# A change to a kernel

A Trainium2 kernel in raw Bass. Each change is traced through the code before it is run; then its result is given, and at the end why.

## The inputs

From the reference program:

~~~python
D_MODEL = 1024
BATCH = 1
SEQ = 1024
DEPTH = 1
DEC_BATCH = 8
DEC_SEQ = 4
PAST_LEN = 1024
PAGE_SIZE = 128
HEAD_DIM = 64
NSA_HEADS = 8
NSA_GROUPS = 2
NSA_HPG = NSA_HEADS // NSA_GROUPS
RET_HEADS = 4
RET_DK = 64
RET_DV = 64
MEM_HEADS = 4
N_MEM = 256
CMP_BLK = 32
CMP_STRIDE = 16
CMP_HID = 256
SLC_BLK = 64
N_SEL = 16
WINDOW = 512
Q_BLK = 128
RET_CHUNK = 128
N_EXPERTS = 32
TOP_K = 4
D_FF = 1024
SWIGLU_LIMIT = 7.0
SWIGLU_ALPHA = 1.702
MOE_BLK = 128
EPS = 1e-6
NEG = -1e30
BIG = 1e9
ROPE_BASE = 10000.0
SLC_RATIO = SLC_BLK // CMP_STRIDE
CMP_OVL = CMP_BLK // CMP_STRIDE - 1
NSA_Q_COLS = NSA_HEADS * HEAD_DIM
NSA_KV_COLS = 2 * NSA_GROUPS * HEAD_DIM
NSA_GATE_COLS = 3 * NSA_HEADS
RET_QK_COLS = RET_HEADS * RET_DK
RET_V_COLS = RET_HEADS * RET_DV
MEM_Q_COLS = MEM_HEADS * HEAD_DIM
SPLIT_SIZES = (NSA_Q_COLS, NSA_KV_COLS, NSA_KV_COLS, NSA_KV_COLS, NSA_GATE_COLS,
               RET_QK_COLS, RET_QK_COLS, RET_V_COLS, RET_V_COLS, MEM_Q_COLS)
~~~

The reference program's inputs, by name, type and shape:

~~~text
x_prompt: float32 [1, 1024, 1024]
x_sample: float32 [8, 4, 1024]
mem_prompt: float32 [1, 256, 1024]
cache_cmp_kv: float32 [1, 80, 128, 2, 2, 64]
cache_slc_kv: float32 [1, 80, 128, 2, 2, 64]
cache_win_kv: float32 [1, 8, 512, 2, 2, 64]
state_ret: float32 [1, 8, 4, 64, 64]
cache_mem_kv: float32 [1, 8, 256, 2, 4, 64]
page_table: int32 [8, 8]
norm1_g: float32 [1, 1024]
w_in: float32 [1, 1024, 2584]
q_norm_g: float32 [1, 64]
k_norm_cmp_g: float32 [1, 64]
k_norm_slc_g: float32 [1, 64]
k_norm_win_g: float32 [1, 64]
cmp_pe_k: float32 [1, 32, 64]
cmp_w1_k: float32 [1, 2048, 256]
cmp_w2_k: float32 [1, 256, 64]
cmp_pe_v: float32 [1, 32, 64]
cmp_w1_v: float32 [1, 2048, 256]
cmp_w2_v: float32 [1, 256, 64]
ret_norm_g: float32 [1, 64]
mem_norm_g: float32 [1, 1024]
w_mem_kv: float32 [1, 1024, 512]
mem_q_norm_g: float32 [1, 64]
mem_k_norm_g: float32 [1, 64]
w_out: float32 [1, 1024, 1024]
norm2_g: float32 [1, 1024]
w_router: float32 [1, 1024, 32]
b_router: float32 [1, 32]
w_up: float32 [1, 32, 1024, 2048]
b_up: float32 [1, 32, 2048]
w_down: float32 [1, 32, 1024, 1024]
b_down: float32 [1, 32, 1024]
~~~

## The kernel

This version passes the check below. Parts that the changes do not touch are left out, as marked.

~~~python
import concourse.bass as bass
from concourse import mybir
from contextlib import ExitStack
ALU = mybir.AluOpType
ACT = mybir.ActivationFunctionType
AX = mybir.AxisListType
F32 = mybir.dt.float32
BF16 = mybir.dt.bfloat16
I32 = mybir.dt.int32
P = 128
D = 1024
KC = D // P
S = 1024
PT = S // P
DB, QS = 8, 4
SR = DB * QS
T = S + SR
NT = PT + 1
HD = 64
# ... lines 20 to 23 left out
CQ, CKC, CKS, CKW, CGT, CRQ, CRK, CRV, CRG, CMQ = 0, 512, 768, 1024, 1280, 1304, 1560, 1816, 2072, 2328
# ... lines 25 to 32 left out
NE, TOPK, FF = 32, 4, 1024
ALPHA, LIMIT = 1.702, 7.0
CAP = 176
# ... lines 36 to 40 left out
NG = -(-CAP // 32)
# ... lines 42 to 87 left out
    ds = np.zeros((P, 4, SR))
# ... lines 89 to 112 left out
    at, packed = {}, []
# ... lines 114 to 153 left out
def phase_project(nc, k):
    i, o, at, C = k.i, k.o, k.at, k.C
    NA = NT + MT
    REST = (IN - 2048) // 4
    SL = [(0, 512), (512, 512), (1024, 512), (1536, 512), (2048, 368), (2416, 168)]
# ... lines 159 to 161 left out
    with ExitStack() as ctx:
        sb = lambda n, s, d=F32: ctx.enter_context(nc.sbuf_tensor(n, s, d))
        ps = lambda n, s, d=F32: ctx.enter_context(nc.psum_tensor(n, s, d))
        sem = k.sem
# ... lines 166 to 196 left out
        s_sT, s_sTm, s_o, s_R = sem("ret_scores"), sem("ret_scores_masked"), sem("ret_out"), sem("ret_state_updated")
# ... lines 198 to 209 left out
        def _(sp):
# ... lines 211 to 215 left out
            def load_w(n):
                c0, cn = SL[n]
# ... lines 218 to 274 left out
            for j in range(2):
                last = NA - 1 if (NA - 1) % 2 == j else NA - 2
# ... lines 277 to 299 left out
        def _(pe):
# ... lines 301 to 332 left out
            def project_sample():
# ... lines 334 to 344 left out
                for c in range(KC):
                    for n in range(4):
                        c0 = 2048 + REST * n
# ... lines 348 to 413 left out
        def _(act):
# ... lines 415 to 441 left out
            def evict_sample():
# ... lines 443 to 453 left out
                for n in range(4):
                    c0 = 2048 + REST * n
# ... lines 456 to 510 left out
        def _(dve):
            n_dc = [0]
            def link(ins):
                n_dc[0] += 1
                ins.then_inc(s_dc, 1)
                dve.wait_ge(s_dc, n_dc[0])
# ... lines 517 to 529 left out
            def norm(t):
# ... lines 531 to 559 left out
                src = zz[:R, CRQ:CRQ + 512].rearrange("p (h x) -> p h x", x=32)
# ... lines 561 to 600 left out
def phase_compress(nc, k):
    i, o, at, C, B = k.i, k.o, k.at, k.C, k.B
# ... lines 603 to 605 left out
    with ExitStack() as ctx:
        sb = lambda n, s, d=F32: ctx.enter_context(nc.sbuf_tensor(n, s, d))
        ps = lambda n, s, d=F32: ctx.enter_context(nc.psum_tensor(n, s, d))
        sem = k.sem
# ... lines 610 to 636 left out
        s_t, s_te = sem("pairs_transposed"), [sem("pairs_evicted_dve"), sem("pairs_evicted_act")]
# ... lines 638 to 645 left out
        s_sg, s_rms, s_rrt, s_st, s_out, s_gt = (sem("silu_sigmoid"), sem("ret_mean_square"), sem("ret_root"), sem("state_updated"),
# ... lines 647 to 836 left out
        def _(dve):
            n_dc = [0]
            def link(ins):
                n_dc[0] += 1
                ins.then_inc(s_dc, 1)
                dve.wait_ge(s_dc, n_dc[0])
            parts = ((P, slice(0, PT), 0, 4 * PT), (SR, slice(PT, NT), 4 * PT, 4 * NT))
            def sample_operands():
# ... lines 845 to 849 left out
                for h in range(4):
                    last = nc.vector.tensor_tensor(vz[:, h], k.rvs[:, h * 64:h * 64 + 64].unsqueeze(1).broadcast_to([SR, DB, HD]),
# ... lines 852 to 868 left out
            def sample_state():
                dve.wait_ge(s_ro, 1)
                for a in range(2):
                    last = nc.vector.tensor_copy(k.oret[:SR, PT, :].rearrange("p (i a e) -> p a i e", i=2, a=2)[:, a], ret_o[a][:])
                last.then_inc(s_rc, 1)
                dve.wait_ge(s_rd, 1)
                for m in range(2):
                    f = st[:, m].rearrange("p b e -> p (b e)")
                    last = nc.vector.scalar_tensor_tensor(out=f, in0=f, scalar=C[:, at["decay"]][:, 2 + m:3 + m], in1=ret_d[m][:],
# ... lines 878 to 885 left out
            def gates():
                dve.wait_ge(s_sg, 2)
                dve.wait_ge(s_s, 16 * 3)
                for R, ts, a, b in parts:
                    hv = lambda x: x[:R, ts].rearrange("p t (h d) -> p (t h) d", d=64)
                    link(nc.vector.tensor_tensor(k.rg[:R, ts], k.rg[:R, ts], silu[:R, ts], ALU.mult))
                    last = nc.vector.tensor_tensor(hv(k.rg), hv(k.rg), gain[:R].unsqueeze(1).broadcast_to([R, b - a, HD]), ALU.mult)
# ... lines 893 to 934 left out
def phase_prompt(nc, k):
    i, o, at, C, B = k.i, k.o, k.at, k.C, k.B
    wide = lambda x: UNITS[x][1] >= 4 and UNITS[x][0] in ("L", "W")
    win = lambda qt: list(range(max(0, qt - 4), qt + 1))
    UNITS = []
# ... lines 940 to 965 left out
    NPT, LAG = 4, 2
# ... lines 967 to 971 left out
    with ExitStack() as ctx:
        sb = lambda n, s, d=F32: ctx.enter_context(nc.sbuf_tensor(n, s, d))
        ps = lambda n, s, d=F32: ctx.enter_context(nc.psum_tensor(n, s, d))
        sem = k.sem
# ... lines 976 to 979 left out
        spare = [t[:].rearrange("p t x -> p (t x)") for t in (k.rg, k.oret, k.rT)]
# ... lines 981 to 989 left out
        s_sc, s_nm, s_ex, s_p = sem("scores_done"), sem("neg_max_ready"), sem("exp_done"), sem("p_scaled")
        s_t, s_te = sem("p_transposed"), sem("pT_evicted")
        s_rt, s_re = sem("ret_transposed"), sem("ret_evicted")
        s_pv, s_o = sem("value_step_done"), sem("attn_out_copied")
# ... lines 994 to 1017 left out
        def _(pe):
            ident = C[:, at["ident"]]
            def scores(x):
# ... lines 1021 to 1031 left out
                elif kind == "M":
                    for h in range(4):
                        b = 64 * (h % 2)
                        c0 = 512 * (h % 2) + 256 * (h // 2)
# ... lines 1036 to 1063 left out
            def turn(y):
# ... lines 1065 to 1076 left out
                else:
                    p = pbuf(qt, c)
                    for n, (j, kt) in enumerate(part):
                        for g in range(G):
                            c0 = base(kind) + j * P
                            mm = nc.tensor.transpose(out[:, (2 * n + g) * P:(2 * n + g + 1) * P], p[:, g, c0:c0 + P], ident)
                mm.then_inc(s_t, 1)
            def values(y):
# ... lines 1085 to 1087 left out
                src = PTs[y % NPT]
# ... lines 1089 to 1131 left out
        def _(act):
            def exponentials(x):
# ... lines 1134 to 1141 left out
                if kind == "M":
                    if qt:
                        act.wait_ge(s_t, last_step[("M", qt - 1, 0)] + 1)
                    for h in range(4):
                        c0 = 512 * (h % 2) + 256 * (h // 2)
# ... lines 1147 to 1154 left out
                for g in range(G):
                    if wide(x) and g:
                        act.wait_ge(s_nm, ex_by[x])
                    src = sc[g][:, 0:w] if wide(x) else t[:, 512 * g:512 * g + w]
# ... lines 1159 to 1162 left out
            def evict(y):
                x, part = STEPS[y]
                kind = UNITS[x][0]
                w = NCMP if kind == "C" else P
                n = 512 if kind in ("C", "M") else 2 * P * len(part)
                act.wait_ge(s_t, y + 1)
                if y >= NPT:
                    act.wait_ge(s_pv, y - NPT + 1)
                nc.scalar.copy(PTs[y % NPT][:w, 0:n], ptp[y % 2][:w, 0:n]).then_inc(s_te, 1)
            for t in range(NT):
                act.wait_ge(s_rt, t + 1)
                src = op[t % 2][:, 0:2 * P].rearrange("p (m x) -> p m x", m=2)[:, :, :rows(t)]
# ... lines 1175 to 1185 left out
        def _(dve):
            n_dc = [0]
            def link(ins):
                n_dc[0] += 1
                ins.then_inc(s_dc, 1)
                dve.wait_ge(s_dc, n_dc[0])
# ... lines 1192 to 1237 left out
            def output(n):
# ... lines 1239 to 1243 left out
                else:
                    dve.wait_ge(s_pv, last_q[qt] + 1)
                    nc.vector.tensor_copy(k.mixT[:, 0:4, q], op[qt % 2][:].rearrange("p (c x) -> p c x", c=HPG)).then_inc(s_o, 1)
# ... lines 1247 to 1271 left out
def load_caches(eng, k, pool):
    for b in range(DB // 2):
        for pg in range(PAGES):
# ... lines 1275 to 1278 left out
            src = k.i["cache_slc_kv"][0, bass.ds(page, 1)].rearrange("o t k g d -> (o t) (k g d)")
            eng.dma_start(k.nat[:, b, pg, :], src).then_inc(k.s_cache_pool if pool else k.s_cache, 16)
        if not pool:
            w = k.i["cache_win_kv"][0, b].rearrange("(m p) k g d -> p m (k g d)", p=P)
            eng.dma_start(k.natw[:, b], w).then_inc(k.s_cache, 16)
def load_w_out(sp, k, half):
    wv = k.i["w_out"][0]
    c0 = slice(half * 512, half * 512 + 512)
    for c in range(4):
        for g in range(G):
            r0 = (4 * g + c) * HD
            sp.dma_start(k.w_out[half][64 * g:64 * g + 64, c, :], wv[r0:r0 + HD, c0]).then_inc(k.s_w_out[half], 16)
    sp.dma_start(k.w_out[half][:, 4:8, :], wv[512:1024, c0].rearrange("(c p) n -> p c n", p=P)).then_inc(k.s_w_out[half], 16)
def phase_sample(nc, k):
    i, o, at, C, B = k.i, k.o, k.at, k.C, k.B
    NB = DB // 2
    SL, NS, WN, NW, CM = 0, 1024, 1056, 1568, 1600
# ... lines 1296 to 1298 left out
    with ExitStack() as ctx:
        sb = lambda n, s, d=F32: ctx.enter_context(nc.sbuf_tensor(n, s, d))
        ps = lambda n, s, d=F32: ctx.enter_context(nc.psum_tensor(n, s, d))
        sem = k.sem
        nat, natw = k.nat, k.natw
# ... lines 1304 to 1317 left out
        gr, gm = sb("gate_rows", [P, 2, 3]), sb("gate_all", [P, 24])
# ... lines 1319 to 1322 left out
        s_t, s_te = sem("cache_transposed"), [sem("cacheT_evicted_dve"), sem("cacheT_evicted_act")]
# ... lines 1324 to 1329 left out
        def load_half(eng, c0, pages, semaphore):
            for b in range(NB):
                for pg in pages:
                    n = (NB + b) * PAGES + pg
                    page = eng.value_load(k.pages[0:1, n:n + 1], min_val=0, max_val=i["cache_slc_kv"].shape[1] - 1)
                    src = i["cache_slc_kv"][0, bass.ds(page, 1)].rearrange("o t k g d -> (o t) (k g d)")
                    eng.dma_start(nat[:, b, pg, c0:c0 + P], src[:, c0:c0 + P]).then_inc(semaphore[b], 16)
        def load_window_half(eng, c0, semaphore):
            for b in range(NB):
                w = i["cache_win_kv"][0, NB + b].rearrange("(m p) k g d -> p m (k g d)", p=P)
                eng.dma_start(natw[:, b, :, c0:c0 + P], w[:, :, c0:c0 + P]).then_inc(semaphore[b], 16)
# ... lines 1341 to 1365 left out
        def _(pe):
            ident = C[:, at["ident"]]
            four = range(4)
            def turn(ch):
# ... lines 1370 to 1375 left out
                for u in four:
# ... lines 1377 to 1380 left out
                    if n >= 3:
                        for e in range(2):
                            pe.wait_ge(s_te[e], evicted(n - 2, e))
                    for m in four:
                        if st == 2:
                            src = nat_m[2 * u + j][:, m % 2, (m // 2) * P:(m // 2 + 1) * P]
                        else:
                            src = nat[:, u, 4 * j + m, 0:P] if j < 2 else natw[:, u, m, 0:P]
                        mm = nc.tensor.transpose(tp[n % 3][:, m, :], src, ident)
                    mm.then_inc(s_t, 1)
            def score(ch):
                st, j = CHUNKS[ch]
                for e in range(2):
                    pe.wait_ge(s_te[e], evicted(4 * ch + 4, e))
# ... lines 1395 to 1416 left out
            def turn_p(st):
                pe.wait_ge(s_p, st + 1)
                for j in range(3):
                    c0 = (SL, SL + 512, WN)[j]
# ... lines 1421 to 1462 left out
            for e in range(2):
                pe.wait_ge(s_te[e], evicted(20, e))
# ... lines 1465 to 1493 left out
            for e in range(2):
                pe.wait_ge(s_te[e], evicted(32, e))
# ... lines 1496 to 1498 left out
        def evict_keys(eng, copy, ch, e):
            for u in range(4):
# ... lines 1501 to 1503 left out
                eng.wait_ge(s_t, n + 1)
                if ch >= 2:
                    eng.wait_ge(s_kb, ch - 1)
                copy(kT[:, ch % 2, u, :], tp[n % 3][:].rearrange("p a b -> p (a b)")).then_inc(s_te[e], 1)
        @block.scalar
        def _(act):
            def exponential(out, src, bias, total, n):
                act.wait_ge(s_nm, n)
                nc.scalar.activation(out, src, ACT.Exp, bias=bias, accum_out=total).then_inc(s_ex, 1)
# ... lines 1513 to 1532 left out
        def _(dve):
            n_dc = [0]
            def link(ins):
                n_dc[0] += 1
                ins.then_inc(s_dc, 1)
                dve.wait_ge(s_dc, n_dc[0])
# ... lines 1539 to 1585 left out
            def mix(st):
                dve.wait_ge(s_ot, 1 if st == 0 else 3)
                for g in range(G):
                    h = slice(64 * g, 64 * g + 64)
                    src = sW[h, 0:P].rearrange("p (b y c q) -> p b y c q", b=NB, y=2, q=QS)[:, :, g]
                    dst = k.mixT[h, 0:4, S + 16 * st:S + 16 * st + 16].rearrange("p c (b q) -> p b c q", q=QS)
                    last = nc.vector.tensor_copy(dst, src)
                last.then_inc(s_mix, 1)
# ... lines 1594 to 1596 left out
            for st in range(2):
                for g in range(G):
                    h = slice(64 * g, 64 * g + 64)
                    src = k.qT[h, :, S + 16 * st:S + 16 * st + 16].rearrange("p c (b q) -> p b c q", q=QS)
                    dst = Qf[h, st, :].rearrange("p (b y c q) -> p b y c q", b=NB, y=2, q=QS)[:, :, g]
                    nc.vector.tensor_copy(dst, src)
            for a in range(2):
                h = slice(64 * a, 64 * a + 64)
                for m in range(2):
                    for y in range(2):
                        dst = Qm_all[h].rearrange("p (x y m r) -> p x y m r", x=4, y=2, m=2)[:, :, y, m, 16 * y + (2 * m + a) * QS:16 * y + (2 * m + a + 1) * QS]
                        src = k.mqT[h, m, S:T].rearrange("p (x y q) -> p x y q", y=2, q=QS)[:, :, y]
                        last = nc.vector.tensor_copy(dst, src)
            last.then_inc(s_q, 1)
# ... lines 1611 to 1633 left out
            for a in range(2):
                h = slice(64 * a, 64 * a + 64)
                for m in range(2):
                    for y in range(2):
                        c0 = (2 * y + m) * P
                        src = sW[h, c0:c0 + P].rearrange("p (x y h q) -> p x y h q", x=4, y=2, q=QS)[:, :, y, 2 * m + a]
                        last = nc.vector.tensor_copy(k.mixT[h, 6 + m, S:T].rearrange("p (x y q) -> p x y q", y=2, q=QS)[:, :, y], src)
            last.then_inc(s_mix, 1)
# ... lines 1642 to 1650 left out
def phase_moe(nc, k):
    i, at, C, B = k.i, k.at, k.C, k.B
    with ExitStack() as ctx:
        sb = lambda n, s, d=F32: ctx.enter_context(nc.sbuf_tensor(n, s, d))
        ps = lambda n, s, d=F32: ctx.enter_context(nc.psum_tensor(n, s, d))
        sem = k.sem
        w = k.w_out
        nat = k.nat[:].rearrange("p b s x -> p (b s x)")
        natw = k.natw[:].rearrange("p b m x -> p (b m x)")
        mix = k.mixT[:].rearrange("p c t -> p (c t)")
        wr = sb("w_router", [P, KC, NE])
        g2, br = k.qT[:, 0, 0:D], k.qT[:, 1, 0:NE]
        gain = k.qT[:, 3, 0:D]
# ... lines 1664 to 1666 left out
        x = [natw[:, D * j:D * j + D] for j in range(2)]
        x2 = [natw[:, 2 * D + D * j:2 * D + D * j + D] for j in range(2)]
        h = [sb(f"h{j}", [P, D]) for j in range(2)]
        hT_e = sb("hT_e", [P, KC, P])
        ss, eps = sb("ss_e", [P, 4 * NT]), sb("eps_e", [P, 1])
        ebase, ones, gT = sb("expert_base", [P, NE]), sb("ones_r", [P, P]), sb("gain_T", [P, KC])
        quarters, gain_s = sb("same_row_of_quarters", [P, 4, 32]), sb("gain_s", [P, 256])
        hot, M = sb("onehot", [P, 2, TOPK, NE]), sb("chosen", [P, NT, NE])
# ... lines 1675 to 1685 stand in the diff
        idx, gate = sb("row_index", [P, 8 * NE], I32), k.rT[:].rearrange("p a b -> p (a b)")[:, 0:8 * NE]
        idx_n, gate_n, bu_n = sb("row_index_cur", [P, 4, 8], I32), sb("gates_cur", [P, 2, 8]), sb("b_up_cur", [P, 4, 16])
        xg = sb("x_rows", [P, NG, 256])
        ysb = natw[:, 0:NG * 256].rearrange("p (a x) -> p a x", a=NG)
        wide = lambda n: natw[:, NG * 256 + 2 * CAP * n:NG * 256 + 2 * CAP * (n + 1)].rearrange("p (b n) -> p b n", b=2)
        gl, ln, sg, gm = (wide(n) for n in range(4))
        old = k.rg_oret[:]
        hT, yT = (old[:, n * KC * PAD:(n + 1) * KC * PAD].rearrange("p (c n) -> p c n", c=KC) for n in range(2))
        aT = old[:, 2 * KC * PAD:2 * KC * PAD + KC * CAP].rearrange("p (c n) -> p c n", c=KC)
        bu_o, bd = sb("b_up_cur_o", [P, 16]), sb("b_down_cur", [P, 8])
        got_o, turned_o = sb("slot_rows_o", [32, 32, 2]), sb("slot_columns_o", [32, 2, 32])
# ... lines 1697 to 1709 left out
        s_o, s_x2, s_ss, s_ms, s_rt, s_h = (sem("e_projected"), sem("x2_ready"), sem("e_squares"), sem("e_mean_square"),
                                            sem("e_root"), sem("h_ready"))
        s_t, s_te, s_ted, s_r, s_l = (sem("x2_transposed"), sem("e_hT_ready"), sem("e_hT_ready_dve"), sem("e_routed"),
                                      sem("logits_ready"))
        s_st = [sem(f"x2_h_stored{j}") for j in range(2)]
        s_m, s_rk, s_e, s_ge, s_d, s_sc = (sem("chosen_ready"), sem("ranks_done"), sem("gate_diff"), sem("gate_exp_done"),
                                           sem("dest_ready"), sem("slots_scattered"))
        s_one, s_gT, s_wr, s_sq = sem("ones_ready"), sem("gain_turned"), sem("router_scaled"), sem("sample_squares_summed")
        s_pc, s_fi, s_ri, s_pd = sem("partial_counts"), sem("first_expert_ready"), sem("gate_sum_inverted"), sem("sample_gates_ready")
        s_ct, s_pl, s_or = sem("rows_counted"), sem("places_ready"), sem("order_spread")
# ... lines 1720 to 1725 stand in the diff
        s_xg, s_hT = [sem(f"rows_gathered{a}") for a in range(NG)], sem("rowsT_ready")
        s_bu, s_up, s_gl, s_ln, s_sg, s_gm, s_a = (sem("b_up_ready"), sem("up_done"), sem("glu_ready"), sem("lin_ready"),
                                                   sem("sigmoid_ready"), sem("glusig_ready"), sem("act_ready"))
# ... lines 1729 to 1734 left out
        by_quarter = lambda ap: ap.rearrange("p (c b j) -> p b c j", b=4, c=KC)
        parts = lambda ap: ap.rearrange("p (b c j) -> p b c j", b=4, c=KC)
        blocks = lambda ap: ap.rearrange("p (c b j) -> p c b j", b=4, j=32)
        half = lambda ap, n: ap.rearrange("p (b y x) -> p y b x", b=4, y=2)[:, n]
        h_quarters = k.h_dram.rearrange("r (b x) -> (r b) x", b=4)
        acc_quarters = k.acc_dram.rearrange("r (b x) -> (r b) x", b=4)
        slots = k.slot_dram.rearrange("e r w -> (e r) w")
        flat = [k.early[:].rearrange("p a b n -> p (a b n)"), nat, mix]
        tiles = [t[:, D * j:D * j + D] for t in flat for j in range(8)]
        summed, natural = tiles[0:NT], tiles[NT:2 * NT]
# ... lines 1745 to 1751 left out
        def need(eng, semaphore, value, absorb=False):
            if isinstance(value, int) and value <= 0:
                return
            eng.wait_ge(semaphore, value)
            if absorb and not isinstance(value, int):
                eng.sem_inc(s_carry, 1)
        def overflow(eng, body):
            eng.wait_ge(s_ov, 1)
            nblk = eng.value_load(obe[0:1, NOB:NOB + 1], min_val=0, max_val=NOB)
            with eng.If(nblk > 0):
                with eng.Fori(0, NOB) as b:
                    with eng.If(b < nblk):
                        body(b)
        def ordered_expert(eng, n):
            at_place = first[0:1, 0:1] if n == 0 else k.order[0:1, PLACES[n]:PLACES[n] + 1]
# ... lines 1767 to 1774 stand in the diff
            wu = i["w_up"][0].rearrange("e (k p) (h q n) -> e p k h q n", p=P, h=2, q=2)
            wd = i["w_down"][0].rearrange("e (q k p) n -> e p q k n", p=P, q=2)
            pick = lambda ap, e: ap[bass.ds(e, 1)].rearrange("o p k n -> (o p) k n")
# ... lines 1778 to 1786 left out
            def load_up(e, q):
                for h in range(2):
                    sp.dma_start(U[q][:, h], pick(wu[:, :, :, h, q, :], e)).then_inc(s_u[q], 16)
# ... lines 1790 to 1794 left out
            sp.dma_start(g2, i["norm2_g"].broadcast_to([P, D])).then_inc(s_g, 16)
# ... lines 1796 to 1800 left out
            for t in range(PT):
                if t + 2 < NT:
                    load_x(t + 2)
                if t == PT - 1:
                    sp.wait_ge(s_fi, 1)
                    e0 = ordered_expert(sp, 0)
                    load_up(e0, 0)
# ... lines 1808 to 1823 stand in the diff
                e = ordered_expert(sp, n)
                for q in range(2):
                    sp.wait_ge(s_up, 8 * n + 4 * q - 4)
                    load_up(e, q)
                sp.wait_ge(s_dn, 8 * n)
                load_down(e)
            def body(b):
                start = sp.value_load(obs[0:1, bass.ds(b, 1)], min_val=0, max_val=NE * TROWS - OB)
                need(sp, s_ix, b + NE, absorb=True)
                sp.dma_start(got_o[0:4], slots[bass.ds(start, OB), :].rearrange("(a i) w -> a i w", i=32)).then_inc(s_io, 16)
                e = overflow_expert(sp, b)
                for q in range(2):
                    need(sp, s_up, 8 * (b + NE) + 4 * q - 4)
                    load_up(e, q)
# ... lines 1838 to 1843 left out
            for t in ORDER:
                sp.dma_start(summed[t][:rows(t)], k.acc_dram[t * P:t * P + rows(t), :]).then_inc(s_out[t], 16)
            sp.wait_ge(s_fin, 16 * NT)
        @block.gpsimd
        def _(pool):
            at_rows = lambda ap: bass.IndirectOffsetOnAxis(ap=ap, axis=0)
# ... lines 1850 to 1859 left out
            for t in range(PT):
                pool.wait_ge(s_d, t + 1)
                for j in range(TOPK):
                    nc.gpsimd.indirect_dma_start(out=slots, out_offset=at_rows(dest[:, t, j:j + 1]),
                                                 in_=pair[:, t, j, :], in_offset=None).then_inc(s_sc, 16)
            pool.wait_ge(s_d, NT)
# ... lines 1866 to 1879 stand in the diff
                    pool.wait_ge(s_ix, n + 3)
                    gather(n + 2, placed(n + 2), groups_of[n + 2])
            def body(b):
                index = lambda a: idx_o[:, a:a + 1]
                need(pool, s_ix, b + NE + 1, absorb=True)
# ... lines 1885 to 1888 left out
        def _(pe):
            ident = C[:, at["ident"]]
            def out(t, n):
                if t >= 2:
                    pe.wait_ge(s_x2, 2 * t - 3 + n)
                if t == 0:
                    pe.wait_ge(s_w[n], 16 * 9)
                for c in range(KC):
                    mm = nc.tensor.matmul(op[t % 2][n][:], k.mixT[:, c, t * P:t * P + P], w[n][:, c, :],
                                          start=(c == 0), stop=(c == KC - 1))
                mm.then_inc(s_o, 1)
            def out_sample(n, chunks):
                if chunks[0] == 0:
                    pe.wait_ge(s_x2, 2 * PT - 3 + n)
                for c in chunks:
                    for b in range(4):
                        mm = nc.tensor.matmul(op[0][n][32 * b:32 * b + 32, 0:P], k.mixT[:, c, S:T],
                                              w[n][:, c, :].rearrange("p (c b j) -> p b c j", b=4, j=32)[:, b],
                                              start=(c == 0), stop=(c == KC - 1))
                if chunks[-1] == KC - 1:
                    mm.then_inc(s_o, 1)
            def turn(t):
                for y in range(2):
                    pe.wait_ge(s_x2, 2 * t + 1 + y)
                    if t >= 1:
                        pe.wait_ge(s_te, 2 * t - 1 + y)
                    for b in range(4):
                        c0 = (2 * b + y) * P
                        mm = nc.tensor.transpose(tp[y][:, b, :], x2[t % 2][:, c0:c0 + P], ident)
                    mm.then_inc(s_t, 1)
            def turn_sample(y):
                pe.wait_ge(s_x2, 2 * PT + 1 + y)
# ... lines 1921 to 1930 stand in the diff
                mm.then_inc(s_r, 1)
            def router_sample(y):
                if y == 0:
                    pe.wait_ge(s_te, 2 * PT + 1)
# ... lines 1935 to 1948 left out
                nc.tensor.matmul(rk[:R, 0:NE], B[:, at["before"]][:, :R], M[:, t, :], start=False, stop=True).then_inc(s_rk, 1)
            out(0, 0)
            out(0, 1)
            pe.wait_ge(s_b, 32)
# ... lines 1953 to 1965 stand in the diff
                if t == PT - 1:
                    pe.wait_ge(s_d, t - 2)
# ... lines 1968 to 1975 left out
            turn(PT - 1)
# ... lines 1977 to 1986 stand in the diff
            nc.tensor.matmul(op[1][1][:, 64:65], quarters[:].rearrange("p q j -> p (q j)"), ss[:, PT:PT + 1], start=True, stop=True).then_inc(s_sq, 1)
# ... lines 1988 to 2027 left out
        def _(act):
            def square(t, n):
                act.wait_ge(s_x2, 2 * t + 1 + n)
                if t >= 2 and n == 0:
                    act.wait_ge(s_st[t % 2], 32 * (t // 2))
                nc.scalar.activation(half(h[t % 2][:], n), half(x2[t % 2], n), ACT.Square,
                                     accum_out=ss[:, (t if n == 0 else NT + t):(t if n == 0 else NT + t) + 1]).then_inc(s_ss, 1)
            def root(t):
                act.wait_ge(s_ms, t + 1)
                nc.scalar.activation(ss[:, 2 * NT + t:2 * NT + t + 1], ss[:, NT + t:NT + t + 1], ACT.Sqrt,
                                     scale=1.0 / D, bias=eps[:]).then_inc(s_rt, 1)
            def evict(t):
                for y in range(2):
                    act.wait_ge(s_t, 2 * t + 1 + y)
                    if t >= 1 and y == 0:
                        act.wait_ge(s_r, t)
                    nc.scalar.copy(hT_e[:, 4 * y:4 * y + 4, :], tp[y][:]).then_inc(s_te, 1)
# ... lines 2045 to 2049 left out
            bdn = i["b_down"][0].rearrange("e (c p) -> (e c) p", p=P).rearrange("(t r) p -> r t p", r=P)
            act.dma_start(braw[:, 0:4, :], bup).then_inc(s_b, 16)
# ... lines 2052 to 2064 stand in the diff
            act.wait_ge(s_t, 2 * PT + 1)
            act.wait_ge(s_r, PT)
            nc.scalar.copy(hT_e[:, 0, :], tp[0][:, 0, :]).then_inc(s_te, 1)
            act.wait_ge(s_x2, 2 * NT)
            act.wait_ge(s_st[0], 32 * 4)
            nc.scalar.activation(h[0][:, 0:256], x2[0][:, 0:256], ACT.Square, accum_out=ss[:, PT:PT + 1]).then_inc(s_ss, 1)
            act.wait_ge(s_sq, 1)
            nc.scalar.activation(ss[:, 2 * NT + PT:2 * NT + PT + 1], op[1][1][:, 64:65], ACT.Sqrt, scale=1.0 / D, bias=eps[:]).then_inc(s_rt, 1)
            nc.scalar.activation(spare[:, 1:2], eps[:], ACT.Exp)
            gates(PT)
            act.wait_ge(s_ri, 1)
            for j in range(TOPK):
# ... lines 2077 to 2084 stand in the diff
                    need(act, s_yr, groups(n) + a + 1)
                    nc.scalar.activation(ysb[:, a, :], ysb[:, a, :], ACT.Copy, scale=gate(a)).then_inc(s_ys, 1)
            placed = lambda n: (lambda a: gate_n[:, n % 2, a:a + 1])
            def body(n, N, e, behind=None):
                need(act, s_yT, n * 8)
                if isinstance(n, int):
                    nc.scalar.copy(gate_n[:, n % 2], gate[:, bass.ds(e * 8, 8)]).then_inc(s_gn, 1)
                nc.scalar.copy(bd[:], k.bdT[:, bass.ds(e * 8, 8)]).then_inc(s_bd, 1)
                for c in range(8):
                    need(act, s_gl, n * 8 + c + 1)
                    nc.scalar.activation(sg[:, c % 2, :N], gl[:, c % 2, :N], ACT.Sigmoid, scale=ALPHA).then_inc(s_sg, 1)
# ... lines 2096 to 2115 left out
            for m, t in enumerate(ORDER):
                R = rows(t)
                dst = k.o["xp"][0, t * P:t * P + P, :] if t < PT else k.o["xs"].rearrange("b s d -> (b s) d")
                if m % 2 == 1:
                    act.wait_ge(s_out[t], 16)
                    nc.scalar.copy(in_order(natural[t][:R]), stored(summed[t][:R])).then_inc(s_nat[1], 1)
# ... lines 2122 to 2124 left out
        def _(dve):
# ... lines 2126 to 2128 left out
            def link(ins):
                n_dc[0] += 1
                ins.then_inc(s_dc, 1)
                dve.wait_ge(s_dc, n_dc[0])
            def rows_out(t, n):
                dve.wait_ge(s_o, 2 * t + 1 + n)
                if n == 0:
                    dve.wait_ge(s_x[t % 2], 16 * (t // 2 + 1))
                    if t >= 2:
                        dve.wait_ge(s_st[t % 2], 32 * (t // 2))
                dst = x2[t % 2].rearrange("p (b y c j) -> p y c b j", b=4, y=2, c=4)[:, n]
                V.tensor_tensor(dst, blocks(op[t % 2][n][:]), blocks(x[t % 2][:, n * 512:n * 512 + 512]), ALU.add).then_inc(s_x2, 1)
            def rows_out_sample(n):
                dve.wait_ge(s_o, 2 * PT + 1 + n)
                if n == 0:
                    dve.wait_ge(s_x[0], 16 * 8)
                    dve.wait_ge(s_st[0], 32 * 4)
                V.tensor_tensor(x2[0][:, n * P:n * P + P], op[0][n][:, 0:P], x[0][:, n * P:n * P + P], ALU.add).then_inc(s_x2, 1)
# ... lines 2147 to 2152 left out
            def normed(t):
                width = D if t < PT else 256
                V.scalar_tensor_tensor(out=h[t % 2][:, :width], in0=x2[t % 2][:, :width], scalar=ss[:, 3 * NT + t:3 * NT + t + 1],
                                       in1=gain if t < PT else gain_s[:], op0=ALU.mult, op1=ALU.mult).then_inc(s_h, 1)
            def choose(t):
                R = rows(t)
                L = k.logits[:R, t % 2, :]
# ... lines 2160 to 2165 left out
                V.tensor_scalar(gd[:R, t % 2, :], v8[:R, 0:TOPK], v8[:R, 0:1], None, ALU.subtract).then_inc(s_e, 1)
                link(V.tensor_copy(f8[:R], i8[:R, 0:TOPK]))
                link(V.tensor_tensor(hot[:R, t % 2], ex[:R].unsqueeze(1).broadcast_to([R, TOPK, NE]), bc(f8[:R], NE), ALU.is_equal))
                link(V.tensor_reduce(M[:R, t, :], hot[:R, t % 2].rearrange("p j e -> p e j"), AX.X, ALU.add))
# ... lines 2170 to 2174 left out
            def destinations(t):
                R = rows(t)
# ... lines 2177 to 2190 stand in the diff
                link(V.scalar_tensor_tensor(out=far[:], in0=rk[:, 64:64 + NE], scalar=float(NE), in1=ex, op0=ALU.mult, op1=ALU.subtract))
                link(V.tensor_reduce(firstf[:, 0:1], far[:], AX.X, ALU.min))
                link(V.tensor_scalar(far[:], far[:], firstf[:, 0:1], -FAR, ALU.is_equal, ALU.mult))
                link(V.tensor_tensor(slot[:], far[:], ex, ALU.mult))
                link(V.tensor_reduce(firstf[:, 1:2], slot[:], AX.X, ALU.add))
                V.tensor_scalar(first[:], firstf[:, 1:2], -1.0 / FAR, None, ALU.mult).then_inc(s_fi, 1)
            V.memset(eps[:], EPS)
# ... lines 2198 to 2201 left out
            V.tensor_copy(pair[:, :, :, 0], bc(k.tok[:, 0:PT], TOPK))
            for j in range(TOPK):
# ... lines 2204 to 2212 left out
            for t in range(PT):
# ... lines 2214 to 2221 left out
                if t == 0:
# ... lines 2223 to 2225 left out
                    V.tensor_copy(k.buT[:], tp[0][:].rearrange("p a b -> p (a b)"))
                    V.tensor_copy(k.bdT[:], tp[1][:, 0:2, :].rearrange("p a b -> p (a b)")).then_inc(s_bc, 1)
                    dve.wait_ge(s_bc, 1)
                    lin = k.buT[:].rearrange("p (e c) -> p e c", e=NE)[:, :, 8:16]
                    V.tensor_scalar(lin, lin, 1.0, None, ALU.add)
                    dve.wait_ge(s_gT, 1)
                    link(V.tensor_copy(gT[:], rk[:, 256:256 + KC]))
                    V.tensor_tensor(wr[:], wr[:], bc(gT[:], NE), ALU.mult).then_inc(s_wr, 1)
                    for b in range(4):
                        V.tensor_copy(gain_s[32 * b:32 * b + 32, :], gain[32 * b:32 * b + 32, 256 * b:256 * b + 256])
# ... lines 2236 to 2242 stand in the diff
            rows_out_sample(1)
# ... lines 2244 to 2254 stand in the diff
            link(V.scalar_tensor_tensor(out=mine[:, 0:1], in0=op[1][0][:NE, NE:NE + 1], scalar=float(NE), in1=C[:NE, at["part"]],
                                        op0=ALU.mult, op1=ALU.subtract))
            link(V.tensor_scalar(bigger[:], k.key[:NE], mine[:, 0:1], None, ALU.is_gt))
            link(V.tensor_reduce(mine[:, 1:2], bigger[:], AX.X, ALU.add))
# ... lines 2259 to 2261 left out
            def take_x(n, ng):
                for a in range(ng):
                    need(dve, s_xg[a], 16 * gathers(a, n + 1), absorb=True)
                    V.transpose(hT[:, :, 32 * a:32 * a + 32], xg[:, a, :].rearrange("p (c j) -> p c j", c=KC)).then_inc(s_hT, 1)
            def give_y(n, ng):
                need(dve, s_yT, n * 8 + 8, absorb=True)
                need(dve, s_acc, groups(n) * 16, absorb=True)
                for a in range(ng):
                    V.transpose(ysb[:, a, :].rearrange("p (c j) -> p c j", c=KC), yT[:, :, 32 * a:32 * a + 32]).then_inc(s_yr, 1)
            def prepare(n, e):
                if n >= 4:
                    dve.wait_ge(s_acc, 16 * groups(n - 3))
                V.tensor_copy(idx_n[:, n % 4], idx[:, bass.ds(e * 8, 8)]).then_inc(s_ix, 1)
                V.tensor_copy(bu_n[:, n % 4], k.buT[:, bass.ds(e * 16, 16)]).then_inc(s_bu, 1)
            def body(n, N, bu, behind=None):
                need(dve, s_bu, n + 1)
                for c in range(8):
                    b = c % 2
                    need(dve, s_up, n * 8 + c + 1)
                    V.tensor_scalar(gl[:, b, :N], up[b][:, 0, :N], bu[:, c:c + 1], LIMIT, ALU.add, ALU.min).then_inc(s_gl, 1)
                    V.tensor_scalar(ln[:, b, :N], up[b][:, 1, :N], bu[:, 8 + c:9 + c], 1.0 - LIMIT, ALU.add, ALU.max).then_inc(s_ln, 1)
                    need(dve, s_sg, n * 8 + c + 1)
                    V.tensor_tensor(gm[:, b, :N], gl[:, b, :N], sg[:, b, :N], ALU.mult).then_inc(s_gm, 1)
# ... lines 2285 to 2289 left out
            def overflow_list():
# ... lines 2291 to 2308 left out
                link(V.tensor_reduce(obf, ob, AX.X, ALU.add))
                link(V.tensor_scalar(obf, obf, float(NE - 1), None, ALU.min))
                V.tensor_copy(obe[:, 0:NOB], obf)
                link(V.tensor_tensor(ob, ex.unsqueeze(1).broadcast_to([P, NOB, NE]), bc(obf, NE), ALU.is_equal))
                link(V.tensor_tensor(ob, ob, st.unsqueeze(1).broadcast_to([P, NOB, NE]), ALU.mult))
                link(V.tensor_reduce(osf, ob, AX.X, ALU.add))
                link(V.scalar_tensor_tensor(out=osf, in0=C[:, at["blk"]], scalar=float(OB), in1=osf, op0=ALU.mult, op1=ALU.add))
                V.tensor_scalar(obs[:], osf, float(NE * TROWS - OB), None, ALU.min).then_inc(s_ov, 1)
            def columns_of(n_is, mine, rows_in, columns, everywhere, index):
# ... lines 2318 to 2323 left out
                ins.then_inc(s_is, 1)
# ... lines 2325 to 2331 stand in the diff
                    ins = V.transpose(turned[:, h_, w_, :], got[:, h_, :, w_])
# ... lines 2333 to 2340 stand in the diff
                    prepare(n + 2, ordered_expert(dve, n + 2))
                body(n, RUN_WIDTHS[n], bu_n[:, n % 4], n - 1 if n else None)
# ... lines 2343 to 2345 left out
            def block_body(b):
# ... lines 2347 to 2351 left out
                V.tensor_copy(bu_o[:], k.buT[:, bass.ds(e * 16, 16)]).then_inc(s_bu, 1)
# ... lines 2353 to 2355 left out
            for m, t in enumerate(ORDER):
                if m % 2 == 0:
                    R = rows(t)
                    dve.wait_ge(s_out[t], 16)
                    V.tensor_copy(in_order(natural[t][:R]), stored(summed[t][:R])).then_inc(s_nat[0], 1)
def program(nc, i, o, at):
    k = Ctx()
    k.i, k.o = i, o
    with ExitStack() as ctx:
        taken = []
        def sem(name):
            taken.append(nc.alloc_semaphore(name))
            return taken[-1]
# ... lines 2369 to 2372 left out
        k.sem = sem
        k.at = {n: slice(a, a + w) for n, (a, w) in at.items()}
        dram = lambda n, s, d=F32: nc.dram_tensor(n, s, d, kind="Internal").ap()
        k.h_dram, k.acc_dram = dram("h_rows", (T + PAD, D)), dram("summed_rows", (T + PAD, D))
        k.slot_dram = dram("slot_tokens_gates", (NE, TROWS, 2))
        sb = lambda n, s, d=F32: ctx.enter_context(nc.sbuf_tensor(n, s, d))
        k.C = sb("tables_sb", [P, i["tables_a"].shape[1]])
# ... lines 2380 to 2382 left out
        k.buT, k.bdT = sb("b_up_T", [P, NE * 16]), sb("b_down_T", [P, NE * 8])
        k.early = sb("w_up0", [P, 2, KC, 512])
        with ExitStack() as att:
# ... lines 2386 to 2424 left out
            with ExitStack() as dec:
                k.nat = dec.enter_context(nc.sbuf_tensor("cache_rows", [P, DB // 2, PAGES, 256], F32))
                k.natw = dec.enter_context(nc.sbuf_tensor("window_rows", [P, DB // 2, 4, 256], F32))
# ... lines 2428 to 2452 left out
    (tables_a, tables_b), at, tokens, slots = shape_tables()
# ... lines 2454 to 2466 left out
~~~

## The check

Each version is built for the chip and then run in the instruction-level simulator with its race detector on. The run must end, and the outputs must be finite and agree with the reference within bounds. A version can fail by a data race, a semaphore race, a deadlock, NaN or inf, wrong values, a read of memory that it has not written, or a refusal by the build. The simulator fills memory that was never written with NaN and refuses most reads of bytes that still belong to an earlier tile. The race detector takes semaphore waits and drains, with what follows from them, as order. Queue order serves between TensorE's matmuls and transposes, except in the row-tile case below; on another engine it does not order a compute instruction's write after an earlier compute instruction's read, whatever the distance. It also counts as data races, when nothing orders them, two engines on one PSUM bank and 32-partition quadrant, reads included; two matmuls from different row tiles of one tiling mode into one bank and quadrant; and two Pool instructions in which different Q7 cores both read or both write the same 16 partitions, the cores being counted from each operand's start partition. A wait on an engine's compute instruction covers its earlier compute instructions. Most reads of SBUF or PSUM bytes last written under another tensor's name are refused, padding included.

## Change 1, to the kernel above

~~~diff
--- before.py
+++ after.py
@@ -1675,11 +1675,12 @@
         v8, i8, f8 = sb("top8", [P, 8]), sb("top8_at", [P, 8], mybir.dt.uint32), sb("top4_at", [P, TOPK])
         gd, gs = sb("gate_exp", [P, 2, TOPK]), sb("gate_sum", [P, 2])
         pair = sb("token_gate", [P, PT, TOPK, 2])
-        slot, hd, df = sb("slot", [P, NE]), sb("slot_hot", [P, TOPK, NE]), sb("destf", [P, TOPK])
+        slot, hd = sb("slot", [P, NE]), sb("slot_hot", [P, TOPK, NE])
         dest, pair_s, dest_s = sb("dest", [P, PT, TOPK], I32), sb("token_gate_s", [P, 2]), sb("dest_s", [P, 1], I32)
         mine, bigger, hot32, number = sb("own_key", [NE, 2]), sb("bigger", [NE, NE]), sb("place_hot", [NE, NE]), sb("expert_number", [NE, P])
         far, firstf, first = sb("first_far_behind", [P, NE]), sb("first_f", [P, 2]), sb("first_expert", [P, 1], I32)
-        spare = sb("table_trigger", [P, 2])
+        spare = sb("table_trigger", [P, 3])
+        slots0 = sb("first_slots", [P, 4])
         U = [k.early[:], nat.rearrange("p (h c n) -> p h c n", h=2, c=KC)]
         Dn = mix[:, 0:8 * D].rearrange("p (q c n) -> p q c n", q=2, c=4)
         got, turned = sb("slot_rows", [P, 2, 32, 2]), sb("slot_columns", [P, 2, 2, 32])
@@ -1720,6 +1721,7 @@
         s_b, s_bt, s_bc, s_n = sem("bias_loaded"), sem("bias_transposed"), sem("bias_ready"), sem("order_ready")
         s_u = [sem(f"up_piece_loaded{q}") for q in range(2)]
         s_wd = [sem(f"down_piece_loaded{q}") for q in range(2)]
+        s_i0, s_hs = sem("first_slots_loaded"), sem("sample_h_stored")
         s_il, s_io, s_is, s_ix = sem("slots_loaded"), sem("block_slots_loaded"), sem("slots_spread"), sem("row_index_ready")
         s_tu, s_rp, s_gc, s_gn = sem("slots_turned"), sem("slots_replicated"), sem("gate_columns_ready"), sem("gates_cur_ready")
         s_z, s_ov = sem("buffers_zeroed"), sem("overflow_listed")
@@ -1767,8 +1769,12 @@
             return eng.value_load(at_place, min_val=0, max_val=NE - 1)
         def overflow_expert(eng, b):
             return eng.value_load(obe[0:1, bass.ds(b, 1)], min_val=0, max_val=NE - 1)
+        def load_first_slots(eng, e, quads):
+            src = k.slot_dram[bass.ds(e, 1), 0:P, 0:1].rearrange("o (a j) w -> (o j) a w", j=32)
+            with nc.allow_non_contiguous_dma(reason="one list, small"):
+                for q in quads:
+                    eng.dma_start(slots0[32 * q:32 * q + 32, :].unsqueeze(2), src).then_inc(s_i0, 16)
         def load_slots(eng, h):
-            eng.wait_ge(s_sc, 16 * (PT * TOPK + 1))
             eng.dma_start(got[:, h], k.slot_dram[16 * h:16 * h + 16, 0:256, :].rearrange("e (a i) w -> e a (i w)", i=32)).then_inc(s_il, 16)
         @block.sync
         def _(sp):
@@ -1808,16 +1814,17 @@
                 sp.wait_ge(s_h, t + 1)
                 sp.dma_start(k.acc_dram[t * P:t * P + P, :], x2[t % 2]).then_inc(s_st[t % 2], 16)
                 sp.dma_start(k.h_dram[t * P:t * P + P, :], h[t % 2][:]).then_inc(s_st[t % 2], 16)
-            sp.wait_ge(s_o, 2 * NT)
-            load_up(e0, 1)
             sp.wait_ge(s_h, NT)
             for b in range(4):
-                c0 = slice(256 * b, 256 * b + 256)
-                sp.dma_start(k.h_dram[S:T, c0], h[0][32 * b:32 * b + 32, 0:256]).then_inc(s_st[0], 16)
-                sp.dma_start(k.acc_dram[S:T, c0], x2[0][32 * b:32 * b + 32, 0:256]).then_inc(s_st[0], 16)
+                sp.dma_start(k.h_dram[S:T, 256 * b:256 * b + 256], h[0][32 * b:32 * b + 32, 0:256]).then_inc(s_hs, 16)
+            sp.wait_ge(s_sc, 16 * (PT * TOPK + 1))
+            load_first_slots(sp, e0, (0, 1))
             load_slots(sp, 0)
+            for b in range(4):
+                sp.dma_start(k.acc_dram[S:T, 256 * b:256 * b + 256], x2[0][32 * b:32 * b + 32, 0:256]).then_inc(s_st[0], 16)
             for a in range(groups_of[0]):
                 sp.wait_ge(s_xg[a], 16)
+            load_up(e0, 1)
             load_down(e0)
             sp.wait_ge(s_n, 1)
             for n in range(1, NE):
@@ -1866,14 +1873,16 @@
             pool.wait_ge(s_pd, 1)
             nc.gpsimd.indirect_dma_start(out=slots, out_offset=at_rows(dest_s[:]), in_=pair_s[:], in_offset=None).then_inc(s_sc, 16)
             placed = lambda n: (lambda a: idx_n[:, n % 4, a:a + 1])
-            pool.wait_ge(s_st[0], 32 * 4 + 128)
+            pool.wait_ge(s_st[0], 32 * 4)
             pool.wait_ge(s_st[1], 32 * 4)
+            pool.wait_ge(s_hs, 64)
             pool.wait_ge(s_ix, 1)
             gather(0, placed(0), groups_of[0])
             nc.gpsimd.memset(yT, 0.0)
             nc.gpsimd.memset(got_o[:], 0.0).then_inc(s_z, 1)
             pool.wait_ge(s_ix, 2)
             gather(1, placed(1), groups_of[1])
+            pool.wait_ge(s_st[0], 32 * 4 + 64)
             for n in range(NE):
                 add_rows(n, placed(n), groups_of[n])
                 if n + 2 < NE:
@@ -1921,10 +1930,10 @@
                 pe.wait_ge(s_te, 2 * PT - 1 + y)
                 nc.tensor.transpose(tp[y][:, 0, :], x2[0][:, y * P:y * P + P], ident).then_inc(s_t, 1)
             def router(t):
-                pe.wait_ge(s_te, 2 * t + 2)
                 if t >= 1:
                     pe.wait_ge(s_l, t)
                 for y in range(2):
+                    pe.wait_ge(s_te, 2 * t + 1 + y)
                     for b in range(4):
                         mm = nc.tensor.matmul(rp[:, 0:NE], hT_e[:, 4 * y + b, :], wr[:, 2 * b + y, :],
                                               start=(y == 0 and b == 0), stop=(y == 1 and b == 3))
@@ -1953,13 +1962,15 @@
             for m in range(6):
                 mm = nc.tensor.transpose(tp[m // 4][:, m % 4, :], braw[:, m, :], ident)
             mm.then_inc(s_bt, 1)
+            out(1, 0)
             pe.wait_ge(s_one, 2)
             for c in range(KC):
                 mm = nc.tensor.matmul(rk[:, 256 + c:257 + c], gain[0:1, c * P:c * P + P], ones[0:1, 0:1], start=True, stop=True)
             mm.then_inc(s_gT, 1)
             for t in range(1, PT):
-                out(t, 0)
-                if t == 1:
+                if t >= 2:
+                    out(t, 0)
+                else:
                     pe.wait_ge(s_bc, 1)
                     pe.wait_ge(s_wr, 1)
                 turn(t - 1)
@@ -1977,10 +1988,10 @@
             out_sample(0, range(0, 4))
             router(PT - 1)
             out_sample(0, range(4, KC))
-            out_sample(1, range(0, 6))
+            out_sample(1, range(0, 4))
             ranks(PT - 1)
             turn_sample(0)
-            out_sample(1, range(6, KC))
+            out_sample(1, range(4, KC))
             router_sample(0)
             turn_sample(1)
             pe.wait_ge(s_ss, 2 * PT + 1)
@@ -2052,13 +2063,15 @@
             act.dma_start(braw[:, 4:6, :], bdn).then_inc(s_b, 16)
             act.wait_ge(s_one, 1)
             for t in range(PT):
+                if t >= 1:
+                    evict(t - 1)
                 square(t, 0)
                 if t >= 1:
-                    evict(t - 1)
                     gates(t - 1)
+                if t == PT - 1:
+                    nc.scalar.activation(spare[:, 2:3], eps[:], ACT.Sqrt)
+                    evict(t)
                 square(t, 1)
-                if t == PT - 1:
-                    evict(t)
                 root(t)
             gates(PT - 1)
             nc.scalar.activation(spare[:, 0:1], eps[:], ACT.Sqrt)
@@ -2077,8 +2090,10 @@
                 last = nc.scalar.activation(pair_s[SR * j:SR * j + SR, 1:2], gd[:SR, PT % 2, j:j + 1], ACT.Copy,
                                             scale=gs[:SR, PT % 2:PT % 2 + 1])
             last.then_inc(s_pd, 1)
+            act.wait_ge(s_sc, 16 * (PT * TOPK + 1))
+            load_first_slots(act, ordered_expert(act, 0), (2, 3))
             load_slots(act, 1)
-            act.wait_ge(s_ix, 1)
+            act.wait_ge(s_ix, 2)
             nc.scalar.copy(gate, spread[:, 8 * NE:16 * NE]).then_inc(s_gc, 1)
             def scaled(n, gate, ng):
                 for a in range(ng):
@@ -2177,14 +2192,15 @@
                 dve.wait_ge(s_rk, t + 1)
                 link(V.tensor_tensor(slot[:R], rk[:R, 0:NE], ebase[:R], ALU.add))
                 link(V.tensor_tensor(hd[:R], hot[:R, t % 2], slot[:R].unsqueeze(1).broadcast_to([R, TOPK, NE]), ALU.mult))
-                link(V.tensor_reduce(df[:R], hd[:R], AX.X, ALU.add))
                 if t < PT:
-                    V.tensor_copy(dest[:, t, :], df[:])
+                    with nc.allow_low_precision(reason="whole numbers, summed in float32"):
+                        V.tensor_reduce(dest[:, t, :], hd[:], AX.X, ALU.add)
                     link(invert(t))
                     V.tensor_scalar(pair[:, t, :, 1], gd[:, t % 2, :], gs[:, t % 2:t % 2 + 1], None, ALU.mult).then_inc(s_d, 1)
                 else:
-                    for j in range(TOPK):
-                        last = V.tensor_copy(dest_s[SR * j:SR * j + SR], df[:SR, j:j + 1])
+                    with nc.allow_low_precision(reason="whole numbers, summed in float32"):
+                        for j in range(TOPK):
+                            last = V.tensor_reduce(dest_s[SR * j:SR * j + SR], hd[:SR, j, :], AX.X, ALU.add)
                     last.then_inc(s_d, 1)
             def first_expert():
                 dve.wait_ge(s_pc, 1)
@@ -2236,7 +2252,8 @@
                 if t == PT - 1:
                     destinations(t - 1)
                 scale_of(t)
-                normed(t)
+                if t < PT - 1:
+                    normed(t)
             choose(PT - 1)
             rows_out_sample(0)
             destinations(PT - 1)
@@ -2244,11 +2261,12 @@
             dve.wait_ge(s_t, 2 * NT)
             dve.wait_ge(s_r, PT)
             V.tensor_copy(hT_e[:, 1, :], tp[1][:, 0, :]).then_inc(s_ted, 1)
+            normed(PT - 1)
             scale_of(PT)
             choose(PT)
-            normed(PT)
             invert(PT).then_inc(s_ri, 1)
             destinations(PT)
+            normed(PT)
             dve.wait_ge(s_ct, 1)
             V.tensor_tensor(k.cnt[:], op[1][0][:, 0:NE], far[:], ALU.subtract)
             V.scalar_tensor_tensor(out=k.key[:], in0=op[1][0][:, 0:NE], scalar=float(NE), in1=ex, op0=ALU.mult, op1=ALU.subtract)
@@ -2325,7 +2343,10 @@
                 need(dve, s_is, n_is + 2, absorb=mine)
                 V.tensor_scalar(index[:], everywhere[:, 0], 4.0, C[:, at["quarter"]], ALU.mult, ALU.add).then_inc(s_ix, 1)
             dve.wait_ge(s_n, 1)
-            experts = [ordered_expert(dve, n) for n in range(2)]
+            e0, e1 = (ordered_expert(dve, n) for n in range(2))
+            dve.wait_ge(s_i0, 64)
+            V.tensor_scalar(idx_n[:, 0, 0:4], slots0[:], 4.0, C[:, at["quarter"]], ALU.mult, ALU.add).then_inc(s_ix, 1)
+            V.tensor_copy(bu_n[:, 0], k.buT[:, bass.ds(e0 * 16, 16)]).then_inc(s_bu, 1)
             dve.wait_ge(s_il, 32)
             for h_ in range(2):
                 for w_ in range(2):
@@ -2333,8 +2354,7 @@
             ins.then_inc(s_tu, 1)
             dve.wait_ge(s_rp, 1)
             link(V.tensor_scalar(idx[:], spread[:, 0:8 * NE], 4.0, C[:, at["quarter"]], ALU.mult, ALU.add))
-            for n in range(2):
-                prepare(n, experts[n])
+            prepare(1, e1)
             for n in range(NE):
                 take_x(n, groups_of[n])
                 if n + 2 < NE:
~~~

### Trace

**1. The hunks, in order.**
- Buffers: `df` goes, `spare` becomes [P,3], and `slots0` [P,4] is new.
- Semaphores: `s_i0` and `s_hs` are new.
- `load_first_slots` copies one expert's 128 slot tokens. The `s_sc` wait moves out of `load_slots`.
- sync: the `s_o` wait goes. The sample h stores now count on `s_hs`. The sample acc stores come after the slot loads, on `s_st[0]`. `load_up(e0, 1)` moves behind the `s_xg` waits.
- gpsimd: `s_st[0]` 128 plus `s_hs` 64 before gather 0, and `s_st[0]` 192 before the adds.
- PE: finer `s_te` waits in `router`, an earlier `out(1, 0)`, and `out_sample(1)` split at 4.
- ACT: `evict` moves ahead of `square`, and half of the first slots is loaded here; `s_ix` 1 becomes 2.
- DVE: reduce straight to int32, `normed` moved, and `idx_n[:, 0]` filled from `slots0`.

**2. Counts.** The even prompt tiles 0, 2, 4, 6 give `s_st[0]` 4×32 = 128, and four acc stores bring it to 192. Four h stores give `s_hs` 64. Two quads from each of two engines give `s_i0` 64. Could the pool's 128 be met by sample stores instead? They are issued after `sp.wait_ge(s_h, NT)`. That follows `rows_out_sample(0)`, which waited `s_st[0]` at 32*4, so the first 128 are unique. `s_ix` is 1 from the new `tensor_scalar`, 2 from `prepare(1, e1)`, then n+1, which agrees with pool's `n + 3` for expert n+2.

**3. The removed `s_o` wait.** `load_up(e0, 1)` writes `nat` and `load_down(e0)` writes `mix`, which the out-projection reads. Is PE done? `s_h` = NT comes after `rows_out_sample(1)`, which waits `s_o` 2*PT+2 = 2*NT. The order survives.

**4. `load_first_slots`.** The source is [32, 4, 1], and the destination `slots0[32q:32q+32].unsqueeze(2)` is also [32, 4, 1]. The scatters are awaited by `s_sc` 16*33 on both issuing engines. On ACT, `first` is read after `s_sc`, which follows `s_d` NT. The `first` write is earlier on DVE, since sync needs `s_fi` before storing tile 7 and `far` is consumed after `s_ct`. `groups_of[0]` is left out, so whether four columns cover expert 0 is not visible.

**5. DVE reduce to int32.** `hd` is produced by a linked multiply, then reduced into `dest[:, t, :]`; whole numbers convert exactly. Before `hd` is rewritten for t+1, `link(invert(t))` waits on a later DVE instruction, which covers the reduce. The sample's four reductions read [32, 32] and write [32, 1] at partitions 0, 32, 64, 96, and the last increments `s_d`. This is ordered.

**6. `normed` moves.** `s_h` still rises in tile order. `normed(7)` reads `x2[1]` and writes `h[1]`; the sample uses `x2[0]` and `h[0]`, so nothing destroys them. `normed(PT)` writes `h[0]` after `scale_of(PT)`, whose body is left out but which needs ACT's root, and that follows the square into `h[0]`. Tile 6 was stored before (`s_st[0]` 128).

**7. ACT and PE order: a cycle?** At t=7 ACT runs evict(6), square(7,0), gates(6), evict(7), square(7,1). evict(7) needs turn(7), which needs `s_x2` 16 from rows_out(7,1), ahead of `scale_of(7)` on DVE. PE's earlier wait `s_d` ≥ 5 needs only older tiles. No cycle appears in the printed lines. `router` waits `s_te` 2t+1, then 2t+2, one for each half of `hT_e` it reads. `out(1, 0)` keeps third place on `s_o` and writes `op[1][0]`, which has no earlier reader.

**8. ACT `s_ix` 2.** `spread` is in the hands of DVE until the linked `idx` write; `prepare(1)` follows it, so ACT's copy of `spread` comes afterwards.

**9. Sample acc stores: who may overwrite their source?** The source is `x2[0][32b:32b+32, 0:256]`, with `x2[0] = natw[:, 2*D : 3*D]`, so columns 2048 to 2303 of `natw`. The expert scratch lives in the same tensor: NG = 6, so `wide(n)` starts at 1536 + 352n. `gl` is 1536–1887, `ln` 1888–2239, `sg` 2240–2591, `gm` 2592–2943. `ln[:, 1]` starts at 2064 and lies in the stored columns at any width; `sg[:, 0]` from 2240 overlaps them too.

Before the change pool waited `s_st[0]` at 256 ahead of gather 0, so every scratch write came after the stores through `s_xg`. Now gather 0 waits 128 and `s_hs` 64 only.

**10. What orders `ln` in body(0) after the acc stores?** On DVE, expert 0, c=1: `need(dve, s_up, 2)`, then `V.tensor_scalar(ln[:, 1, :N], ...)`. `s_up` comes from PE, fed by `hT` and piece q=0 of w_up. `hT` comes from `take_x(0)`, which waits `s_xg`, from gather 0, from `s_hs` 64, `s_st[0]` 128 and `s_ix` 1. `s_ix` 1 follows `s_i0`, whose sync loads were issued before the acc stores. `s_il` likewise comes from a load issued before them. Piece q=0 was loaded at t=7, also before.

Pool's 192 wait stands after gather(1) and after `s_z`, so only `add_rows` and later gathers follow it; `give_y`'s `s_acc` wait at n=0 is 0 and skipped. Sync never waits `s_st[0]` after issuing them.

**11. Could a queue close it?** Piece q=1 is issued after the acc stores on sync, but c=1 belongs to q=0 (`8 * n + 4 * q - 4` gives four chunks a piece). Besides, the Trainium skill's DMA page states that completion is not FIFO per issuing engine. So DVE's write of `natw` 2064 onward is unordered with a DMA reading 2048–2303. ACT's sigmoid into `sg` has the same fault. The omitted PE and DVE lines might hold a wait, but none printed does, and the former pool wait made one unnecessary.

**12. Weighing.** The other moves closed on printed lines, except the hidden `groups_of[0]`. The lost order between the sample's acc stores and the reuse of `x2[0]` as `ln`/`sg` holds on every schedule in terms of happens-before, and is met in expert 0. The forecast is a data race.

Verdict before the run: it fails with a data race (chance of passing: 12 in 100).

### Result

The version failed with a data race.

~~~text
RaceCondition: Single-core race (core 0)
WRITE(window_rows) without proper synchronization with prior op READ(window_rows) that updates x2_h_stored0 to 144, but this WRITE only waited on x2_h_stored0 >= 128 since its last clear or decrement (1 increments before that are not counted). The prior op is SDMA packets on HWDGE queue of SP (qSPDynamicHW) engines 0,1,2,3,4,5,6,7,8,9,10,11,12,13,14,15 (#276 on engine 0).
Prior Instruction I-10644 :  SP DMACopy out=[dt.float32@summed_rows_set+1048576:[[1024, 32], [1, 256]]] in=[dt.float32@window_rows_set+2048:[[4096, 32], [1, 256]]] queue=qSPDynamicHW mode=Copy oob_is_err=True cce_op=AluOpType.bypass single_packet=False ant_dge_precooked=True  update:S[x2_h_stored0]+=16
Current Instruction I-21456 : ACT Activation wait:S[glu_ready]>=1 out=[dt.float32@window_rows_set+2240:[[4096, 128], [1, 128]]] in=[dt.float32@window_rows_set+1536:[[4096, 128], [1, 128]], 0, 1.702, 0] func=ActivationFunctionType.Sigmoid  update:S[sigmoid_ready]++1
~~~

## Trying a fix

Steps 9 to 11 found this: the first sample acc store (x2_h_stored0 to 144, columns 2048 to 2303) against ACT's `sg[:, 0]` from 2240, ordered only after 128. One DVE wait for 192 before expert 0's scratch covers `ln` directly and `sg` through `s_gl`, keeping gather 0 early.

~~~diff
--- before.py
+++ after.py
@@ -2360,4 +2360,6 @@
                 if n + 2 < NE:
                     prepare(n + 2, ordered_expert(dve, n + 2))
+                if n == 0:
+                    dve.wait_ge(s_st[0], 32 * 4 + 64)
                 body(n, RUN_WIDTHS[n], bu_n[:, n % 4], n - 1 if n else None)
                 if n == 1:
~~~

The even prompt tiles and four acc stores make exactly 192, so the wait is reachable. Those stores wait on nothing that DVE does from expert 0's body onward, so no cycle is added. Every `gl`, `ln` and `gm` write follows the wait, and `sg` follows `s_gl`. The reported width of 128 also fits the four columns of `slots0`. A later fault hidden by the stopped run remains possible, but the order at issue closes. Chance of passing: 87 in 100.

The patched version passed the check.

The run confirms that one DVE wait at 192 ahead of `body(0)` closes the reported race and adds no deadlock; the patched version was not run on a chip. It is a cure: DVE's scratch follows the wait directly, ACT's sigmoid through `s_gl`. Gather 0 and `take_x(0)` stay early. Given up is the overlap of the acc stores with expert 0's first `gl` and `ln`, which miss the stored columns. No other printed place needs mending.

## Why change 1 failed

The deciding rule is that a compute engine's write must be ordered after a DMA's earlier read of the same bytes. A wait for that DMA's full semaphore count gives this order, directly or through another engine. A wait for the full count of a later DMA on the same rings gives it too, because within one ring a later packet's write comes after an earlier packet's read. The sigmoid had neither. Before the change, pool's wait for all the sample stores ahead of gather 0 carried that order to the scratch through `s_xg`. Nothing printed keeps a chip from storing a sigmoid in place of a sum; this was not run on one.

The trace in hindsight. Steps 9 and 10 decided it and hold: the scratch offsets, the stored columns and the lowered wait all recount, and the cause is the reported one. Step 11 ends rightly, because c=0 and c=1 need only piece q=0, but its "Besides" gives no ground for it. That completion is not FIFO leaves writes unordered, while an earlier read in a ring still comes before a later packet's write there. A write that had waited for all of piece q=1 would thus follow the stores' reads on every ring that both use. Step 12 claims too much in "closed on printed lines, except the hidden `groups_of[0]`": step 6 also rests on the left-out body of `scale_of`, and step 4 on a call of `first_expert` that is not printed.

The trace led with `ln[:, 1]` at c=1; the report names its second example, `sg[:, 0]`, already written at c=0. With N=128, `ln[:, 0]` covers 1888 to 2015 and misses the stores, so the sigmoid comes first.

"Sync never waits `s_st[0]` after issuing them" rested partly on left-out lines; the message, crediting only 128, shows that no such wait reached the sigmoid. The doubt in step 4 is likely settled: I-21456 has width 128, four groups of 32, and the patched version passes with `slots0` at four columns.

To carry over. When a change lowers or delays a wait on DMA stores, list every later write to the stores' source bytes, scratch views of the same tensor included, and find what orders each after the stores' reads, most plainly a wait at the full new count.
